# A change to a kernel

A Trainium2 kernel in raw Bass. Each change is traced through the code before it is run; then its result is given, and at the end why.

## The inputs

From the reference program:

~~~python
D_MODEL = 2048
BATCH = 1
SEQ = 256
DEPTH = 1
DEC_BATCH = 1
DEC_SEQ = 32
PAST_LEN = 128
CHUNK = 64
HEAD_DIM = 64
H_A = 12
KV_A = 4
H_IDX = 8
D_IDX = 64
TOPK_MAX = 256
H_B = 10
KV_B = 2
WINDOW = 128
B_PREV = WINDOW // CHUNK
H_C = 10
C_PREV = 8
C_REACH = C_PREV * CHUNK
C_MAX_REL = 256
D_MIX = (H_A + H_B + H_C) * HEAD_DIM
D_FF = 5504
N_BUCKETS = 32
T5_MAX_DIST = 1024
EPS = 1e-6
NEG = -1e30
ATTN_SCALE = HEAD_DIM ** -0.5
IDX_SCALE = (H_IDX * D_IDX) ** -0.5
SPLIT_WIDTHS = (H_A * HEAD_DIM, KV_A * HEAD_DIM, KV_A * HEAD_DIM, H_IDX * D_IDX, D_IDX, H_IDX,
                H_B * HEAD_DIM, KV_B * HEAD_DIM, KV_B * HEAD_DIM,
                H_C * HEAD_DIM, H_C * HEAD_DIM, H_C * HEAD_DIM)
D_IN = sum(SPLIT_WIDTHS)
kernel_name = 'hybrid_streaming_encoder_step'
_drawn_inputs = setup_inputs
def setup_inputs(seed: int = 0) -> dict:
    key = jax.random.key(seed)
    ks = jax.random.split(key, 20)
    nrm = lambda k, shape, s: jax.random.normal(k, shape, jnp.float32) * s
    n_b = min(WINDOW, PAST_LEN)
    n_c = min(C_REACH, PAST_LEN)
    return {
        'x_prompt': nrm(ks[0], (BATCH, SEQ, D_MODEL), 1.0),
        'x_sample': nrm(ks[1], (DEC_BATCH, DEC_SEQ, D_MODEL), 1.0),
        'cache_a_k': nrm(ks[2], (DEPTH, DEC_BATCH, PAST_LEN, KV_A, HEAD_DIM), 1.0),
        'cache_a_v': nrm(ks[3], (DEPTH, DEC_BATCH, PAST_LEN, KV_A, HEAD_DIM), 1.0),
        'cache_a_kidx': nrm(ks[4], (DEPTH, DEC_BATCH, PAST_LEN, D_IDX), 1.0),
        'cache_b_k': nrm(ks[5], (DEPTH, DEC_BATCH, n_b, KV_B, HEAD_DIM), 1.0),
        'cache_b_v': nrm(ks[6], (DEPTH, DEC_BATCH, n_b, KV_B, HEAD_DIM), 1.0),
        'cache_c_k': nrm(ks[7], (DEPTH, DEC_BATCH, n_c, H_C, HEAD_DIM), 1.0),
        'cache_c_v': nrm(ks[8], (DEPTH, DEC_BATCH, n_c, H_C, HEAD_DIM), 1.0),
        'w_in': nrm(ks[9], (DEPTH, D_MODEL, D_IN), D_MODEL ** -0.5),
        'w_out': nrm(ks[10], (DEPTH, D_MIX, D_MODEL), D_MIX ** -0.5),
        'qk_norm': 1.0 + nrm(ks[11], (DEPTH, 6, HEAD_DIM), 0.01),
        'sinks': nrm(ks[12], (DEPTH, H_B), 0.5),
        'c_rel_bias': nrm(ks[13], (DEPTH, 2 * C_MAX_REL + 1, H_C), 0.1),
        't5_rel_bias': nrm(ks[14], (N_BUCKETS, H_A + H_B), 0.1),
        'norm_gains': 1.0 + nrm(ks[15], (DEPTH, 3, D_MODEL), 0.01),
        'w_ffn_gate': nrm(ks[16], (DEPTH, 2, D_MODEL, D_FF), D_MODEL ** -0.5),
        'w_ffn_up': nrm(ks[17], (DEPTH, 2, D_MODEL, D_FF), D_MODEL ** -0.5),
        'w_ffn_down': nrm(ks[18], (DEPTH, 2, D_FF, D_MODEL), D_FF ** -0.5),
    }
def setup_inputs(seed=0):
    import zlib
    import numpy as np
    out = dict(_drawn_inputs(seed))
    spreads = {}
    factors = {'qk_norm': 5.254, 'sinks': 8.0, 'c_rel_bias': 7.729, 't5_rel_bias': 4.903}
    for name, (base, spread) in spreads.items():
        noise = np.random.default_rng([zlib.crc32(name.encode()), seed]).standard_normal(out[name].shape)
        drawn = base * np.exp(spread * noise) if base else spread * noise
        out[name] = __import__('jax').numpy.asarray(drawn.astype(out[name].dtype))
    for name, factor in factors.items():
        out[name] = (out[name] * factor).astype(out[name].dtype)
    return out
~~~

## The kernel

This version passes the check below. Parts that the changes do not touch are left out, as marked.

~~~python
from contextlib import ExitStack
import numpy as np
import concourse.bass as bass
from concourse import mybir
ALU = mybir.AluOpType
ACT = mybir.ActivationFunctionType
AX_X = mybir.AxisListType.X
F32 = mybir.dt.float32
F32R = mybir.dt.float32r
P = 128
HD = 64
CHUNK = 64
# ... lines 13 to 30 left out
def in_columns():
# ... lines 32 to 40 left out
    strips = [whole(qi + i * P) for i in range(4)] + [whole(ki)] + [whole(ka + i * P) for i in range(4)] + [whole(kb), whole(vb)]
    for i in range(5):
        strips += [whole(kc + i * P), whole(qc + i * P), heads(qb + i * HD, qb + (5 + i) * HD), whole(vc + i * P)]
    for i in range(3):
        strips += [heads(qa + (s * 6 + i) * HD, qa + (s * 6 + 3 + i) * HD) for s in range(2)]
    return np.concatenate(strips)
# ... lines 47 to 54 left out
class Phase:
    def __init__(self, name, strips, tiles, n0, ld0, **more):
        self.name, self.strips, self.tiles, self.n0, self.ld0 = name, strips, tiles, n0, ld0
        self.more = more
def plan_phases(d_tiles, f_tiles):
    phases, n, ld = [], 0, 0
    thirds = [f_tiles - 2 * (f_tiles // 3), f_tiles // 3, f_tiles // 3]
    def add(name, strips, tiles, **more):
        nonlocal n, ld
        phases.append(Phase(name, strips, tiles, n, 0 if name == "wo" else ld, **more))
        n += strips
        ld += 0 if name == "wo" else strips
    for ffn in range(2):
        f0 = 0
        for t, size in enumerate(thirds):
            add("up", 2 * size, d_tiles, ffn=ffn, f0=f0, size=size, first=t == 0)
# ... lines 71 to 81 left out
def encoder_step(nc, x, cak, cav, caki, cbk, cbv, cck, ccv, w_in, w_out, qk_norm, sinks, c_bias, t5_bias,
# ... lines 83 to 85 left out
    D = w_out.shape[0]
    PAST = cav.shape[2]
    D_FF = w_gate.shape[1]
    NT = T_P + T_S
    DT, FT = D // P, D_FF // P
# ... lines 91 to 94 left out
    phases = plan_phases(DT, FT)
    thirds = [p.more["size"] for p in phases if p.name == "up"][:3]
    ctx = ExitStack()
    with ctx:
        def sb(name, shape, dt=F32, scope=ctx):
            return scope.enter_context(nc.sbuf_tensor(name, shape, dt))
        def sem(name):
            return ctx.enter_context(nc.semaphore(name))
        x_room = sb("gains_and_x", [P, 3 * DT + DT * NT])
        g_cols = x_room[:, 0:3 * DT]
        xT = x_room[:, 3 * DT:3 * DT + DT * NT].rearrange("p (k n) -> p k n", n=NT)
# ... lines 106 to 115 left out
        h_hi, h_lo, _ = right_sides("h_hi_and_lo", DT)
        raw = [sb(f"raw{s}", [P, 16, P]) for s in range(2)]
        w_hi = [sb(f"w_hi{s}", [P, 16, P], F32R) for s in range(2)]
        w_lo = [sb(f"w_lo{s}", [P, 16, P], F32R) for s in range(2)]
# ... lines 120 to 134 left out
        table_first = sb("table_first", [P, 3])
        warm = gu_room[:, 0:512]
# ... lines 137 to 146 left out
        with ExitStack() as scope:
            x_sq = sb("x_sq", [P, DT, NT], F32, scope)
# ... lines 149 to 196 left out
        bank_m = psum[7]
        vec_dram = nc.dram_tensor("bias_vectors", (H_A + H_B, VEC), F32, kind="Internal").ap()
        ld = [sem("strip_loaded0"), sem("strip_loaded1")]
        ld_wo = [sem("wo_strip_loaded0"), sem("wo_strip_loaded1")]
        ld_half = [sem("wo_half_strip_loaded0"), sem("wo_half_strip_loaded1")]
        hi_rdy = sem("w_hi_ready")
        lo_rdy = sem("w_lo_ready")
        used = sem("strip_multiplied")
        evac = sem("product_read")
        part_used = sem("wo_strip_half_multiplied")
        x_in = [sem(f"x_piece_loaded{c}") for c in range(5)]
        t5_in = sem("t5_table_and_places_loaded")
        small_in = sem("small_inputs_loaded")
        cache_in = sem("key_caches_loaded")
# ... lines 211 to 228 left out
        hlo_rdy = sem("h_lo_ready")
# ... lines 230 to 279 left out
        def first_no(i):
            return sum(k.stop < DT for _, k in FIRST[:i + 1])
# ... lines 282 to 291 left out
        def strip_no(ph, j, s):
            return j * 2 + (ph.n0 + s)
        def buf(ph, s):
            return (ph.n0 + s) % 2
        def raw_tile(ph, j, s):
            n = strip_no(ph, j, s)
            return raw_second[s] if isinstance(n, int) and n in (2, 3) else raw[buf(ph, s)]
        def strip_landed(eng, ph, j, s):
            n = strip_no(ph, j, s)
# ... lines 301 to 303 left out
            eng.wait_ge(ld[buf(ph, s)], j * 32 + ((ph.ld0 + s) // 2 * 32 - 32))
        def half_tiles(ph, half):
            return (slice(0, 8), slice(8, ph.tiles))[half ^ (ph.name == "wo")]
        def following(ph, j, s):
            if ph.name == "prep" and j * 2 + s == ph.strips - 1:
# ... lines 309 to 311 left out
            if isinstance(j, int) and j == ph.strips // 2 - 1 and ph.name != "prep":
                return (ph.next, 0, 0) if ph.next else None
            return ph, j + 1, 0
        def bodies(eng, ph, body, peel_first=False, strips=2):
            count = ph.strips // strips
# ... lines 317 to 319 left out
            with eng.Fori(start, count - 1) as i:
# ... lines 321 to 373 left out
        def run_outputs(v):
            group, part = divmod(v - 2, 3)
            return [group * 6 + u for u in ((0, 1), (2,), (3, 4, 5))[part]] if v >= 2 else []
# ... lines 377 to 390 left out
        def split_no(ph, j, s, half):
            if ph.name == "wo" and isinstance(j, int) and j == 1:
                return strip_no(ph, 1, 0) * 2 + (1 + s + 2 * half)
            return strip_no(ph, j, s) * 2 + (half + 1)
# ... lines 395 to 401 left out
        def _(sp):
            def pieces(ph, j, s):
                half = [slice(0, 8), slice(8, ph.tiles)]
# ... lines 405 to 413 left out
                return [(raw_tile(ph, j, s)[:, k, :], w[bass.ds(row, P), k, :]) for k in half]
            def load(ph, j, s, what=None, landed=None):
                n = strip_no(ph, j, s)
                if isinstance(n, int) and n in (4, 5):
                    sp.wait_ge(lo_rdy, (n - 3) * 2)
                elif not (isinstance(n, int) and n < 4):
                    sp.wait_ge(lo_rdy, n * 2 - 2)
                for dst, src in what or pieces(ph, j, s):
                    sp.dma_start(dst, src).then_inc(landed or ld[buf(ph, s)], 16)
            for ph in phases:
                if ph.name in ("up", "down"):
                    first = 1 if ph.n0 == 0 else 0
                    if first:
                        for i, (s, k) in enumerate(FIRST):
                            if s == 0:
                                cols = slice(3 * DT + k.start * NT if i else 0, 3 * DT + k.stop * NT)
                                sp.dma_start(x_room[:, cols], x[:, cols]).then_inc(x_in[x_piece(i)], 16)
                            sp.dma_start(raw[s][:, k, :], (w_gate, w_up)[s][0][0:P, k, :]).then_inc(first_in[i], 16)
                        load(ph, 1, 0, landed=second_in[0])
                        load(ph, 1, 1, landed=second_in[1])
                        for c in range(2):
                            sp.dma_start(qk_cols[c * HD:(c + 1) * HD, :], qk_norm).then_inc(small_in, 16)
                        sp.dma_start(sink_rows[:, :, :].rearrange("p a b -> p (a b)"), bass.AP(sinks.tensor, 0, [[0, P], [1, H_B]])).then_inc(small_in, 16)
                        sp.dma_start(kt_a[:, :, T_P:T_P + PAST], cak.rearrange("(t p) k -> p t k", p=P)).then_inc(cache_in, 16)
                        for c in range(2):
                            sp.dma_start(kt_i[c * HD:(c + 1) * HD, T_P:T_P + PAST], caki).then_inc(cache_in, 16)
                        sp.dma_start(kt_b[:, T_P:T_P + PAST], cbk).then_inc(cache_in, 16)
                        sp.dma_start(kc_cache[:, :, :], cck.rearrange("(t p) k -> p t k", p=P)).then_inc(cache_in, 16)
                        sp.dma_start(v_a[:, 2, :], cav[0, 0].rearrange("t h d -> t (h d)")).then_inc(vcache_in, 16)
                        sp.dma_start(v_b[:, 2, :], cbv[0, 0].rearrange("t h d -> t (h d)")).then_inc(vcache_in, 16)
                        load(ph, 2, 0)
                        load(ph, 2, 1)
                    with sp.Fori(3 * first, ph.strips // 2) as j:
                        load(ph, j, 0)
                        load(ph, j, 1)
                elif ph.name == "prep":
                    for t in range(ph.strips):
                        load(ph, t // 2, t % 2)
                elif ph.name in ("cb", "a"):
                    with sp.Fori(0, ph.strips // 2) as j:
                        load(ph, j, 0)
                        load(ph, j, 1)
                else:
                    for j in range(2):
                        for s in range(2):
                            load(ph, j, s, landed=ld_wo[s])
                    for half in range(2):
                        for s in range(2):
                            sp.wait_ge(lo_rdy, split_no(ph, 1, s, half))
                            dst, src = pieces(ph, 2, s)[1 - half]
                            sp.dma_start(dst, src).then_inc((ld_half if half == 0 else ld_wo)[s], 16)
                    with sp.Fori(3, ph.strips // 2) as j:
                        for s in range(2):
                            load(ph, j, s, landed=ld_wo[s])
            sp.wait_ge(evac, phases[-1].n0 + DT)
            sp.dma_start(yt[(DT - 1) * P:DT * P, P:NT], y_t[1][:, P:NT]).then_inc(y_out[1], 16)
# ... lines 470 to 474 left out
        def _(pe):
            def products(ph, j, s, rhs, ks, n, first_k, last_k, when=None, bank=None):
                for k in ks:
# ... lines 478 to 480 left out
                    b = buf(ph, s)
                    out = (bank or bank_w[b])[:, 0:NT].rearrange("p (i s) -> p i s", s=2)
                    pe.matmul(out, w_hi[b][:, k, :], hi, start=(k == first_k), stop=False)
                    pe.matmul(out, w_hi[b][:, k, :], lo, start=False, stop=False)
                    mm = pe.matmul(out, w_lo[b][:, k, :], hi, start=False, stop=(k == last_k))
                return mm
            def strip(ph, j, s, rhs, when=None, part=(0, None)):
                n = strip_no(ph, j, s)
                a, b = part[0], part[1] or ph.tiles
# ... lines 490 to 496 left out
                if a < 8:
                    if a == 0 or isinstance(n, int) and n == 2:
                        pe.wait_ge(lo_rdy, n * 2 + 1)
                    mm = products(ph, j, s, rhs, range(a, min(b, 8)), n, 0, ph.tiles - 1, when, bank)
                if b > 8:
                    if a <= 8:
                        pe.wait_ge(lo_rdy, n * 2 + 2)
# ... lines 504 to 517 left out
            def x_norm(index):
                pe.wait_ge(acc_rdy, DT * (index + 1))
# ... lines 520 to 541 left out
            def settled():
                pe.sem_inc(pe_passed, 1)
            def scores(U, r, b, q, kt, paired):
                if not (paired and b == 1) and not (isinstance(U, int) and U < 1):
                    pe.wait_ge(s_add, U)
                if r == 2:
                    settled()
                for c in range(2):
                    half = slice(c * HD, (c + 1) * HD)
                    mm = pe.matmul(bank_s[c][:, b * T_P:b * T_P + NKEY[r]], q[half, FULL[r]],
                                   kt[half, KEY0[r]:KEY0[r] + NKEY[r]], start=True, stop=True)
                mm.then_inc(qk_done, 1)
            def turn_p(U, r, b, slot):
# ... lines 555 to 558 left out
                if r == 2:
                    settled()
# ... lines 561 to 587 left out
            def attention(body, turn, piece, sums):
# ... lines 589 to 601 left out
                def pv(u):
                    p, r = divmod(u, 3)
                    if u == 0:
                        pe.wait_ge(m_free, turn + 1)
# ... lines 606 to 608 left out
                turn_rows(turn, z_v_wide, P)
# ... lines 610 to 629 left out
            def last_bodies():
                order = [11, 12, 13, 14, 15, 8, 9, 10, 6, 7, 0, 3, 1, 4, 2, 5]
                def wo(j, s, first, last):
                    ph, ks = phase["wo"], order[first:last]
                    n, bank = strip_no(ph, j, s), wo_bank(j, s)
                    if first == 0:
                        if isinstance(j, int) and j == 2:
                            pe.wait_ge(evac, strip_no(ph, 0, s) + 1)
                        elif bank is None:
# ... lines 639 to 643 left out
                        pe.wait_ge(lo_rdy, split_no(ph, j, s, 0))
                    def when(k):
                        if k == order[8]:
                            pe.wait_ge(lo_rdy, split_no(ph, j, s, 1))
# ... lines 648 to 651 left out
                def piece(v):
                    j, k = divmod(v, 3)
                    if v < 9:
                        a, b = (0, 11, 22, 32)[k:k + 2]
                        for s in range(2):
                            lo, hi = max(a - 16 * s, 0), min(b - 16 * s, 16)
                            if lo < hi:
                                strip(phase["a"], j, s, h_rhs, part=(lo, hi))
# ... lines 660 to 718 left out
                with pe.Fori(3, phase["wo"].strips // 2) as j:
                    wo(j, 0, 0, 16)
                    wo(j, 1, 0, 16)
            def prep_items(step):
                for it in PREP_ITEMS.get(step, []):
                    if it[0] == "n":
                        head_sum(misc_no[it], norm_no[it])
                    elif it[0] == "v":
                        tile, strips = {"va0": (2, 8), "va1": (3, 9), "vb": (9, 11)}[it[1]]
                        pe.wait_ge(evac, phase["prep"].n0 + strips)
# ... lines 729 to 737 left out
                    elif it[0] == "i":
# ... lines 739 to 743 left out
                        for c in range(2):
                            half = slice(c * HD, (c + 1) * HD)
                            mm = pe.matmul(psum[2 + u % 2 * 2 + c][0:ROWS[r], 0:NKEY[r]],
                                           z_prep[half, 4 + t, TOK[r]], kt_i[half, KEY0[r]:KEY0[r] + NKEY[r]],
                                           start=True, stop=True)
                        mm.then_inc(iq_done, 1)
            def keep_warm(count):
                for _ in range(count):
                    pe.matmul(bank_m[:, :], warm[:, 0:P], warm, start=True, stop=True)
# ... lines 753 to 755 left out
            def first_pair(ph):
                for i, (s, ks) in enumerate(FIRST):
                    if i == 3:
                        t5_vectors()
                    if ks.stop < DT:
                        pe.wait_ge(first_lo, first_no(i))
                    else:
                        pe.wait_ge(lo_rdy, 2 * s + 2)
                    def when(k, s=s):
                        if s == 0:
                            pe.wait_ge(hlo_rdy, k + 1)
                    mm = products(ph, 0, s, h_rhs, range(ks.start, ks.stop), s, 0, DT - 1, when, early_bank(s))
                    if ks.stop == DT:
# ... lines 769 to 773 left out
            def h_when(index):
                def when(k):
                    pe.wait_ge(hlo_rdy, DT * index + k + 1)
                return when
            gated = 0
            for ph in phases:
                if ph.name == "up":
                    if ph.n0 == 0:
                        first_pair(ph)
                        strip(ph, 1, 0, h_rhs)
                        strip(ph, 1, 1, h_rhs)
                        pe.wait_ge(cache_in, 16 * 5)
                        x_norm(0)
                        strip(ph, 2, 0, h_rhs)
                        strip(ph, 2, 1, h_rhs)
                    elif ph.more["first"]:
                        strip(ph, 0, 0, h_rhs, h_when(2))
                        x_norm(2)
                        strip(ph, 0, 1, h_rhs)
                    with pe.Fori(3 if ph.n0 == 0 else 1 if ph.more["first"] else 0, ph.strips // 2) as j:
                        strip(ph, j, 0, h_rhs)
                        strip(ph, j, 1, h_rhs)
                elif ph.name == "down":
# ... lines 797 to 801 left out
                            pe.wait_ge(gul_rdy, g + last + 1)
                    with pe.Fori(0, ph.strips // 2) as j:
                        strip(ph, j, 0, gu_rhs, gu_when)
                        strip(ph, j, 1, gu_rhs, gu_when)
                    gated += ph.tiles
                elif ph.name == "prep":
                    strip(ph, 0, 0, h_rhs, h_when(1))
                    x_norm(1)
                    strip(ph, 0, 1, h_rhs)
                    for t in range(2, ph.strips):
                        strip(ph, t // 2, t % 2, h_rhs)
                        prep_items(t)
                    pe.wait_ge(vcache_in, 32)
                elif ph.name == "cb":
# ... lines 816 to 845 left out
        def _(act):
            act.dma_start(t5_rows[:, :], t5_bias).then_inc(t5_in, 16)
            act.dma_start(hot[:, :], onehot).then_inc(t5_in, 16)
            def split(at, halves=(0, 1)):
                if at is None:
                    return
                ph, j, s = at
                n = strip_no(ph, j, s)
                if 0 in halves:
                    if ph.name == "wo" and isinstance(j, int) and j == 2:
                        act.wait_ge(ld_half[s], 16)
                    elif ph.name == "wo":
                        act.wait_ge(ld_wo[s], wo_landed(j))
                    else:
                        strip_landed(act, ph, j, s)
                    if ph.name == "wo" and isinstance(j, int) and j in (1, 2):
                        act.wait_ge(part_used, 2 * j + (s - 1))
                    elif not (isinstance(n, int) and n < 2):
                        act.wait_ge(used, n - 1)
                if 1 in halves and ph.name == "wo" and isinstance(j, int) and j in (1, 2):
                    if j == 2:
                        act.wait_ge(ld_wo[s], wo_landed(j))
                    act.wait_ge(used, n - 1)
                for half in halves:
                    k = half_tiles(ph, half)
                    b = buf(ph, s)
                    if isinstance(n, int) and n == 2 and half == 0:
                        act.activation(w_hi[b][:, 0:4, :], raw_tile(ph, j, s)[:, 0:4, :], ACT.Copy).then_inc(second_hi, 1)
                        k = slice(4, 8)
                    act.activation(w_hi[b][:, k, :], raw_tile(ph, j, s)[:, k, :], ACT.Copy).then_inc(hi_rdy, 1)
            def h_tile(index, j):
                H = j + DT * index
# ... lines 878 to 880 left out
            def h_upper(index, j):
                act.activation(h_hi[:, j, :, :], two_rows(xT[:, j, :]), ACT.Copy, scale=g_cols[:, bass.ds(j + index * DT, 1)]).then_inc(hhi_rdy, 1)
            def x_norm(index):
# ... lines 884 to 887 left out
                act.activation(sd_x[:, :], bank_m[:, 0:NT], ACT.Sqrt, bias=eps[:, :]).then_inc(m_free, 1)
# ... lines 889 to 891 left out
            def deviation(m, q):
# ... lines 893 to 895 left out
                act.activation(sd[:, 0:NT], misc_bank(m)[:, 0:NT], ACT.Sqrt, bias=eps[:, :]).then_inc(m_free, 1)
            def set_deviation(m, b, keys, pairs):
# ... lines 898 to 908 left out
                act.activation(sd[:, 0 if keys else c0:c1], misc_bank(m)[:, 0 if keys else c0:c1], ACT.Sqrt, bias=eps[:, :])
                c0, c1 = NT + 8 + 2 * pairs[0], NT + 8 + 2 * pairs[-1] + 2
                act.activation(sd[0:T_S, c0:c1], misc_bank(m)[0:T_S, c0:c1], ACT.Sqrt, bias=eps[0:T_S, :]).then_inc(m_free, 1)
            def place_v(m, v, cols):
                act.wait_ge(m_done, m + 1)
                act.activation(v[:, 0:2, cols], misc_bank(m)[:, 0:2 * P].rearrange("p (t c) -> p t c", t=2), ACT.Copy)
                act.activation(v[0:T_S, 3, cols], misc_bank(m)[0:T_S, 2 * P:3 * P], ACT.Copy).then_inc(m_free, 1)
# ... lines 916 to 925 left out
            def copy_t(U, u, turned=None):
# ... lines 927 to 931 left out
                if r < 2:
                    k = 4 - 2 * r
                    a = act.activation(p_t[r][:, 0:k, :], pt[:, 0:k, :], ACT.Copy)
                else:
                    act.activation(p_t[r][:, 0:2, 0:T_S], pt[:, 0:2, 0:T_S], ACT.Copy)
                    a = act.activation(p_t[r][0:T_S, 2:4, 0:T_S], pt[0:T_S, 2:4, 0:T_S], ACT.Copy)
                a.then_inc(c_done, 1)
            def out_hi(U, p, tile):
                act.wait_ge(pv_done, U + (3 * p + 3))
                act.activation(o_hi[:, tile, :, :], two_rows(bank_o[:, 0:NT]), ACT.Copy).then_inc(ohi_rdy, 1)
            def prep_items(step):
                for it in PREP_ITEMS.get(step, []):
# ... lines 944 to 952 left out
                    elif it[0] == "w":
                        act.wait_ge(m_done, misc_no[it] + 1)
                        act.activation(w_tok[:, 0:2, :], misc_bank(misc_no[it])[:, 0:2 * H_IDX].rearrange("p (t c) -> p t c", t=2), ACT.Copy)
                        act.activation(w_tok[0:T_S, 2, :], misc_bank(misc_no[it])[0:T_S, 2 * H_IDX:3 * H_IDX], ACT.Copy).then_inc(m_free, 1)
# ... lines 957 to 966 left out
            def attention_pairs(body, turn, splits, tiles, sums):
                U = body * 6
                for j in range(4):
                    if j == 0:
# ... lines 971 to 973 left out
                        place_v(turn, v_c, slice(0, P))
# ... lines 975 to 1014 left out
            def first_piece(i):
# ... lines 1016 to 1020 left out
                ins = act.activation(w_hi[s][:, k, :], raw[s][:, k, :], ACT.Copy)
                if k.stop < DT:
                    ins.then_inc(first_hi, 1)
                else:
                    ins.then_inc(hi_rdy, 2)
                if s == 0:
                    for t in range(k.start + 1, k.stop):
                        h_upper(0, t)
            def x_squares(half):
                k = slice(8 * half, 8 * half + 8)
                act.activation(x_sq[:, k, :], xT[:, k, :], ACT.Square).then_inc(x_sq_rdy, 1)
            act.wait_ge(warm_rdy, 1)
            act.activation(table_first[:, :], warm[:, 0:3].bitcast(F32), ACT.Copy)
            act.wait_ge(pads_rdy, PADS)
            for i in range(len(FIRST)):
                first_piece(i)
            for ph in phases:
                if ph.name == "up":
                    F0 = sum(p.more["size"] for p in phases[:phases.index(ph)] if p.name == "up")
                    def body(j, ph=ph, F0=F0):
                        F = j + F0
                        n = strip_no(ph, j, 0)
                        begin = isinstance(n, int) and n == 0
                        if begin:
                            split((ph, 1, 0))
                            x_squares(0)
                            split((ph, 1, 1))
                            x_squares(1)
                            split((ph, 2, 0))
                            x_norm(0)
                            split((ph, 2, 1))
                        elif isinstance(n, int) and n == 2:
                            split((ph, 3, 0))
                        elif not (isinstance(n, int) and n == 4):
                            split(following(ph, j, 0))
                            if ph.more["first"] and isinstance(j, int) and j == 0:
                                x_norm(2 * ph.more["ffn"])
                        act.wait_ge(evac, n + 1)
# ... lines 1059 to 1064 left out
                        act.activation(gu_hi[:, j, :, :], two_rows(gu[:, :]), ACT.Copy).then_inc(guh_rdy, 1)
                    bodies(act, ph, body, peel_first=3 if ph.n0 == 0 else ph.more["first"])
                elif ph.name == "down" or ph.name == "wo":
                    index = 1 if ph.name == "down" else 2
                    h_after = ph.name == "wo" or (ph.more["last"] and ph.more["ffn"] == 0)
                    final = ph.next is None
# ... lines 1071 to 1073 left out
                    def body(j, ph=ph, index=index, h_after=h_after, final=final):
                        for s in range(2):
# ... lines 1076 to 1091 left out
                            if h_after:
                                act.wait_ge(evac, strip_no(ph, j, s) + 1)
                                h_tile(index, j * 2 + s)
                    bodies(act, ph, body, peel_first=3 if ph.name == "wo" else final)
                    if final:
                        act.wait_ge(y_half, 1)
                        act.dma_start(yt[(DT - 1) * P:DT * P, 0:P], y_t[1][:, 0:P]).then_inc(y_out[1], 16)
                elif ph.name == "prep":
# ... lines 1100 to 1105 left out
                    for t in range(2, ph.strips):
                        split(following(ph, t // 2, t % 2))
                        prep_items(t)
                elif ph.name == "cb":
# ... lines 1110 to 1118 left out
                    with act.Fori(2, 4) as i:
# ... lines 1120 to 1123 left out
            act.wait_ge(y_out[0], DT // 2 * 16)
            act.wait_ge(y_out[1], DT // 2 * 16 + 16)
        @block.vector
        def _(dve):
# ... lines 1128 to 1132 left out
            def split(at, halves=(0, 1)):
                if at is None:
                    return
                ph, j, s = at
                n = strip_no(ph, j, s)
                for half in halves:
                    k = half_tiles(ph, half)
                    b = buf(ph, s)
                    if isinstance(n, int) and n == 2 and half == 0:
                        dve.wait_ge(second_hi, 1)
                        dve.tensor_tensor(w_lo[b][:, 0:4, :], raw_tile(ph, j, s)[:, 0:4, :], w_hi[b][:, 0:4, :].bitcast(F32), ALU.subtract)\
                           .then_inc(second_lo, 1)
                        k = slice(4, 8)
                    dve.wait_ge(hi_rdy, split_no(ph, j, s, half))
                    dve.tensor_tensor(w_lo[b][:, k, :], raw_tile(ph, j, s)[:, k, :], w_hi[b][:, k, :].bitcast(F32), ALU.subtract)\
                       .then_inc(lo_rdy, 1)
            def h_tile(index, j):
                H = j + DT * index
                dve.wait_ge(sqx_rdy, H + (1 - DT))
# ... lines 1152 to 1154 left out
                dve.scalar_tensor_tensor(h_lo[:, j, :, :], two_rows(xT[:, j, :]), g_cols[:, bass.ds(j + index * DT, 1)],
                                         h_hi[:, j, :, :].bitcast(F32), ALU.mult, ALU.subtract).then_inc(hlo_rdy, 1)
# ... lines 1157 to 1192 left out
            def smax(kind, body, u):
# ... lines 1194 to 1228 left out
                else:
# ... lines 1230 to 1235 left out
                    dve.tensor_tensor(snk[b][0:m, :], nmax[b][0:m, :], ns, ALU.subtract).then_inc(mx_rdy, 1)
# ... lines 1237 to 1250 left out
            def out_lo(body, p, tile):
                dve.wait_ge(ohi_rdy, body * 2 + (p + 1))
                dve.tensor_tensor(o_lo[:, tile, :, :], two_rows(bank_o[:, 0:NT]), o_hi[:, tile, :, :].bitcast(F32), ALU.subtract).then_inc(olo_rdy, 1)
# ... lines 1254 to 1268 left out
                out_lo(body, 1, tiles[1])
            def last_bodies():
                dve.wait_ge(mask_rdy, 3)
                def unit(g):
                    return ("cb" if g < 6 else "a"), 4 + g // 6, g % 6
                def part(x, half):
                    split(run_strip(x), (half,))
                def scales(m, p, body):
                    set_inverses(m, body, False, (p,))
                def whole(j, t):
                    dve.wait_ge(qn_rdy, j * 2 + (9 + t))
                    read(phase["a"].n0 + j * 2 + t, buf(phase["a"], t), z_q[t][:, :]).then_inc(evac, 1)
                for v in range(12):
                    j, k = divmod(v, 3)
                    g0, g1 = run_scored(v)
                    if k == 0 and j:
                        scales(MISC_A0 + 2 * j - 1, 0, j + 4)
                    smax(*unit(g0))
                    if k == 1 and j:
                        scales(MISC_A0 + 2 * j, 1, j + 4)
                    smax(*unit(g1))
                    if k < 2 and j:
                        out_lo(j + 3, k, run_tile(j + 3, k))
                    if k == 2 and 0 < j < 3:
                        part(2 * j + 2, 1)
                    if k and j < 3:
                        whole(j, k - 1)
                    inverse(*unit(g0))
                    if k == 0 and j:
                        part(2 * j + 1, 1)
                    inverse(*unit(g1))
                    if v == 0:
                        part(2, 0)
                    elif v == 1:
                        part(2, 1)
                    elif k == 1 and j < 3:
                        part(2 * j + 2, 0)
                    elif k == 2 and j < 3:
                        part(2 * j + 3, 0)
                    elif k:
                        split((phase["wo"], 1, k - 1), (0,))
                for p in range(2):
                    out_lo(7, p, run_tile(7, p))
            def prep_items(step):
                for it in PREP_ITEMS.get(step, []):
# ... lines 1314 to 1335 left out
            def top_keys(r, first, last):
                m, n, rounds = ROWS[r], NKEY[r], (K_P if r < 2 else K_S) // 8
                acc = idx_acc[r][0:m, :]
                if first == 0:
# ... lines 1340 to 1343 left out
                for _ in range(first, last):
# ... lines 1345 to 1348 left out
            dve.memset(warm.bitcast(F32), 1.0).then_inc(warm_rdy, 1)
# ... lines 1350 to 1355 left out
            def first_piece(i):
                s, k = FIRST[i]
                def lower(t):
                    dve.wait_ge(hhi_rdy, t + 1)
                    dve.scalar_tensor_tensor(h_lo[:, t, :, :], two_rows(xT[:, t, :]), g_cols[:, t:t + 1], h_hi[:, t, :, :].bitcast(F32),
                                             ALU.mult, ALU.subtract).then_inc(hlo_rdy, 1)
                if s == 0:
                    lower(k.start)
                if k.stop < DT:
                    dve.wait_ge(first_hi, first_no(i))
                else:
                    dve.wait_ge(hi_rdy, 2 * s + 2)
                ins = dve.tensor_tensor(w_lo[s][:, k, :], raw[s][:, k, :], w_hi[s][:, k, :].bitcast(F32), ALU.subtract)
                if k.stop < DT:
                    ins.then_inc(first_lo, 1)
                else:
                    ins.then_inc(lo_rdy, 2)
# ... lines 1373 to 1375 left out
            def x_sums():
# ... lines 1377 to 1379 left out
                dve.tensor_tensor(sumsq[:, :], x_sq[:, 0, :], x_sq[:, 1, :], ALU.add).then_inc(acc_rdy, DT)
            def place_others():
                dve.wait_ge(t5_done, 1)
                dve.tensor_copy(vec_t5[:, :], bank_o[0:H_A + H_B, 0:VEC]).then_inc(t5_rdy, 1)
                dve.wait_ge(small_in, 16 * 3)
                link(dve.tensor_scalar(neg_sinks[:, :, :].rearrange("p a b -> p (a b)"), sink_rows[:, :, :].rearrange("p a b -> p (a b)"),
                                       -1.0, None, ALU.mult))
            for i in range(len(FIRST)):
                first_piece(i)
            for ph in phases:
                if ph.name == "up":
                    F0 = sum(p.more["size"] for p in phases[:phases.index(ph)] if p.name == "up")
                    def body(j, ph=ph, F0=F0):
                        F = j + F0
                        n = strip_no(ph, j, 0)
                        later = not (isinstance(F, int) and F == 0)
                        if isinstance(n, int) and n == 0:
                            split((ph, 1, 0))
                            split((ph, 1, 1))
                            x_sums()
                            split((ph, 2, 0))
                            x_norm(0, 0)
                            read(0, 0, g_act[:, :]).then_inc(evac, 1)
                            read(1, 1, u_act[:, :]).then_inc(evac, 1)
                            split((ph, 2, 1))
                            place_others()
                        else:
                            if not (isinstance(n, int) and n in (2, 4)):
                                split(following(ph, j, 0))
                            if ph.more["first"] and isinstance(j, int) and j == 0:
                                x_norm(2 * ph.more["ffn"], ph.n0)
                            if later:
                                dve.wait_ge(sig_rdy, F)
                            read(n, buf(ph, 0), g_act[:, :]).then_inc(evac, 1)
# ... lines 1414 to 1417 left out
                            if later:
                                dve.wait_ge(gu_rdy, F)
                            read(n + 1, buf(ph, 1), u_act[:, :]).then_inc(evac, 1)
                        dve.wait_ge(evac, n + 2)
                        dve.wait_ge(sig_rdy, F + 1)
                        if later:
                            dve.wait_ge(gul_rdy, F)
                            dve.wait_ge(guh_rdy, F)
                        dve.tensor_tensor(gu[:, :], g_sig[:, :], u_act[:, :], ALU.mult).then_inc(gu_rdy, 1)
                        dve.wait_ge(gu_rdy, F + 1)
                        dve.wait_ge(guh_rdy, F + 1)
                        dve.tensor_tensor(gu_lo[:, j, :, :], two_rows(gu[:, :]), gu_hi[:, j, :, :].bitcast(F32), ALU.subtract).then_inc(gul_rdy, 1)
                    bodies(dve, ph, body, peel_first=3 if ph.n0 == 0 else ph.more["first"])
                elif ph.name in ("down", "wo"):
                    index = 1 if ph.name == "down" else 2
                    factor = 0.5 if ph.name == "down" else 1.0
                    h_after = ph.name == "wo" or (ph.more["last"] and ph.more["ffn"] == 0)
                    done = 1 if ph.name == "down" and ph.more["ffn"] == 0 else 2 if ph.name == "wo" else 3
                    dve.wait_ge(hlo_rdy, DT * done)
# ... lines 1437 to 1441 left out
                    final = ph.next is None
                    def body(j, ph=ph, index=index, factor=factor, h_after=h_after, final=final):
                        for s in range(2):
                            n = strip_no(ph, j, s)
# ... lines 1446 to 1454 left out
                            src = (wo_bank(j, s) if early else None) or bank_w[buf(ph, s)]
                            if final and isinstance(d, int) and d == DT - 1:
                                dve.scalar_tensor_tensor(dst[:, 0:P], bank_w[buf(ph, s)][:, 0:P], factor, xT[:, d, 0:P], ALU.mult, ALU.add)\
                                   .then_inc(y_half, 1)
                                dve.scalar_tensor_tensor(dst[:, P:NT], bank_w[buf(ph, s)][:, P:NT], factor, xT[:, d, P:NT], ALU.mult, ALU.add)\
# ... lines 1460 to 1471 left out
                        if early and j == 0:
                            split((ph, 2, 0), (0,))
                            dve.wait_ge(evac, strip_no(ph, 0, 1) + 1)
# ... lines 1475 to 1477 left out
                elif ph.name == "prep":
                    def body(j, ph=ph):
                        n = strip_no(ph, j, 0)
# ... lines 1481 to 1483 left out
                        read(n, buf(ph, 0), z_prep[:, 4 + j * 2, :]).then_inc(evac, 1)
                        split(following(ph, j, 1))
                        read(n + 1, buf(ph, 1), z_prep[:, 4 + j * 2 + 1, :]).then_inc(evac, 1)
# ... lines 1487 to 1490 left out
                    b = buf(ph, 0)
                    read(n, b, zw, rows=slice(HD, HD + H_IDX))
                    for copy in range(2):
                        for cols, first in ((slice(0, T_P), 0), (slice(T_P, NT), T_P + PAST)):
                            dst = kt_i[copy * HD:(copy + 1) * HD, first:first + cols.stop - cols.start]
# ... lines 1496 to 1498 left out
                    for t in range(5, ph.strips):
                        split(following(ph, t // 2, t % 2))
                        dst = z_prep[:, t - 5 if t < 9 else t - 1, :]
                        read(ph.n0 + t, buf(ph, t % 2), dst).then_inc(evac, 1)
                        dve.wait_ge(evac, ph.n0 + t + 1)
                        prep_items(t)
                elif ph.name == "cb":
                    zs = [z_k, z_q[0], z_q[1], z_v]
                    for t in range(4):
                        split(following(ph, t // 2, t % 2))
                        read(ph.n0 + t, buf(ph, t % 2), zs[t][:, :]).then_inc(evac, 1)
                        dve.wait_ge(evac, ph.n0 + t + 1)
                        prep_items(11 + t)
                    def body(i, ph=ph):
                        n = i * 4 + ph.n0
                        m = i * MISC_CB + (MISC_CB0 - MISC_CB)
                        def whole(t):
# ... lines 1516 to 1521 left out
                            read(n + t, buf(ph, t % 2), zs[t][:, :]).then_inc(evac, 1)
# ... lines 1523 to 1527 left out
                    with dve.Fori(2, 4) as i:
# ... lines 1529 to 1533 left out
        def _(pool):
# ... lines 1535 to 1537 left out
                               pattern=[[-1, P]], channel_multiplier=1).then_inc(consts, 1)
            pool.wait_ge(consts, 1)
            for pad in (z_v_wide[:, NT:WIDE], q_wide[0][:, NT:WIDE], q_wide[1][:, NT:WIDE], p_t[2][:, 2:4, 0:T_S],
                        v_a[:, 3, :], v_b[:, 3, :], v_c[:, 3, :]):
                pool.memset(pad, 0.0).then_inc(pads_rdy, 1)
            def settled():
                pool.sem_inc(pool_passed, 1)
            pool.wait_ge(hlo_rdy, DT)
            for src, dst in ((cbv, sbv), (ccv, scv)):
                pool.dma_start(dst[0, 0, 0:P - T_S], src[0, 0, T_S:P]).then_inc(misc_out, 16)
            for src, dst in ((cbk, sbk), (cck, sck)):
                pool.dma_start(dst[:, 0:P - T_S], src[:, T_S:P]).then_inc(misc_out, 16)
            pool.wait_ge(cache_in, 16 * 5)
            pool.wait_ge(small_in, 16 * 3)
            pool.wait_ge(t5_rdy, 1)
            pool.dma_start(vec_dram[0:H_A + H_B, :], vec_t5[:, :]).then_inc(vec_out, 16)
            pool.wait_ge(vec_out, 16)
            def windows(first, step, count, apart):
                return bass.AP(vec_dram.tensor, first * VEC, [[step * VEC, count], [1, P], [apart * VEC, 2], [1, T_P]])
# ... lines 1557 to 1559 left out
            def load_bias(kind, at, p, body):
                if not (isinstance(body, int) and body == 0):
                    pool.wait_ge(s_add, body * 6 + (3 * p - 3))
                    settled()
                pool.dma_start(bias_rev[p][:, :, :], win[kind][at]).then_inc(bias_ld[p], 16)
                if kind in "bc":
                    pool.wait_ge(bias_ld[p], body * 16 + 16)
                    settled()
                    if kind == "b":
                        pool.memset(bias_rev[p][CHUNK:P, :, T_P - CHUNK:T_P], NEG).then_inc(window_msk, 1)
                        pool.wait_ge(window_msk, body + 1)
                        settled()
                    pool.memset(bias_rev[p][0:CHUNK, :, 0:CHUNK], NEG).then_inc(bias_rdy, 1)
                    pool.wait_ge(bias_rdy, body * 2 + (p + 1))
                    settled()
            def place_c_cache(i):
                pool.tensor_copy(kt_c[:, T_P:T_P + PAST], kc_cache[:, i, :]).then_inc(kc_rdy, 1)
                pool.wait_ge(kc_rdy, i + 1)
                settled()
                pool.dma_start(v_c[:, 2, :], ccv_t[:, bass.ds(i * P, P)]).then_inc(vc_ld, 16)
            ccv_t = ccv[0, 0].rearrange("t h d -> t (h d)")
            def place_q(b, p, n_done, number, gain):
                z = z_q[p]
                square(z, 1 + p, n_done, number)
                if not (isinstance(b, int) and b == 0):
                    pool.wait_ge(qk_done, b * 6 + (3 * p - 3))
                    settled()
                pool.tensor_scalar(q_n[p][:, :], z[:, :], qk_cols[:, gain:gain + 1], ATTN_SCALE, ALU.mult, ALU.mult).then_inc(qn_rdy, 1)
                pool.wait_ge(qn_rdy, b * 2 + (p + 1))
                settled()
            def key_squares(b, n_done):
                pool.wait_ge(evac, n_done)
                settled()
                pool.tensor_tensor(sq_set[0], z_k[:, :], z_k[:, :], ALU.mult).then_inc(key_sq, 1)
                pool.wait_ge(key_sq, b * 2 + 1)
                settled()
                pool.tensor_copy(key_hi, sq_set[0]).then_inc(key_sq, 1)
                pool.wait_ge(key_sq, b * 2 + 2)
                settled()
                pool.tensor_tensor(key_lo, sq_set[0], key_hi.bitcast(F32), ALU.subtract).then_inc(set_sq, 1)
                pool.wait_ge(set_sq, set_squares(b, 0))
                settled()
            def square(z, which, n_done, number):
                pool.wait_ge(evac, n_done)
                settled()
                pool.tensor_tensor(sq_set[which], z[:, :], z[:, :], ALU.mult).then_inc(set_sq, 1)
                pool.wait_ge(set_sq, number)
                settled()
            def store_v(m, v, cols, prompt, sample, first):
                pool.wait_ge(m_free, m + 1)
                settled()
                pool.dma_start(prompt.rearrange("(t p) c -> p t c", p=P), v[:, first:2, cols]).then_inc(v_out, 16)
                pool.dma_start(sample, v[0:T_S, 3, cols]).then_inc(v_out, 16)
            def store_k(kt, prompt, sample, first):
                pool.dma_start(prompt, kt[:, first:T_P]).then_inc(k_out, 16)
                pool.dma_start(sample, kt[:, T_P + PAST:KEYS]).then_inc(k_out, 16)
            flat = lambda x: x[0, 0].rearrange("t h d -> t (h d)")
            def store_c(m, i):
# ... lines 1618 to 1620 left out
                settled()
# ... lines 1622 to 1628 left out
            a_ph = next(p for p in phases if p.name == "a")
            for step in range(5, 15):
# ... lines 1631 to 1636 left out
                for it in PREP_ITEMS[step]:
                    if it[0] == "v":
                        store_v(misc_no[it], *v_place(it[1]))
                    if it[0] == "k":
# ... lines 1641 to 1644 left out
                        settled()
                        store_k(*k_place(it[1]))
            def attend(body, nxt, at, turn, project):
                U, b = body * 6, body + 1
                if project == "cb":
                    key_squares(b, b * 4 + (cb.n0 + 1))
                if turn is not None:
                    store_c(turn, body)
                if nxt:
                    load_bias(nxt[0], at, 0, b)
                if project == "cb":
                    place_q(b, 0, b * 4 + (cb.n0 + 2), set_squares(b, 1), 4)
                    place_q(b, 1, b * 4 + (cb.n0 + 3), set_squares(b, 2), 2)
                elif project == "a":
                    place_q(b, 0, b * 2 + (a_ph.n0 - 10 + 1), a_squares(b, 0), 0)
                if nxt and nxt[0] == "c":
                    pool.wait_ge(pv_done, U + 3)
                    settled()
                    place_c_cache(at)
                if nxt:
                    load_bias(nxt[1], at, 1, b)
                if project == "a":
                    place_q(b, 1, b * 2 + (a_ph.n0 - 10 + 2), a_squares(b, 1), 0)
            attend(0, ("c", "b"), 1, MISC_CB0, "cb")
            with pool.Fori(1, 4) as i:
                attend(i, ("c", "b"), i + 1, i * MISC_CB + MISC_CB0, "cb")
            attend(4, ("a0", "a1"), 0, MISC_A0, "a")
            with pool.Fori(5, 7) as i:
# ... lines 1673 to 1724 left out
~~~

## The check

Each version is built for the chip and then run in the instruction-level simulator with its race detector on. The run must end, and the outputs must be finite and agree with the reference within bounds. A version can fail by a data race, a semaphore race, a deadlock, NaN or inf, wrong values, a read of memory that it has not written, or a refusal by the build. The simulator fills memory that was never written with NaN and refuses most reads of bytes that still belong to an earlier tile.

## Change 1, to the kernel above

~~~diff
--- before.py
+++ after.py
@@ -201,6 +201,7 @@
         ld_half = [sem("wo_half_strip_loaded0"), sem("wo_half_strip_loaded1")]
         hi_rdy = sem("w_hi_ready")
         lo_rdy = sem("w_lo_ready")
+        pool_lo = sem("w_lo_half_made_by_pool")
         used = sem("strip_multiplied")
         evac = sem("product_read")
         part_used = sem("wo_strip_half_multiplied")
@@ -1273,6 +1274,9 @@
                     return ("cb" if g < 6 else "a"), 4 + g // 6, g % 6
                 def part(x, half):
                     split(run_strip(x), (half,))
+                def by_pool(number):
+                    dve.wait_ge(pool_lo, number)
+                    dve.sem_inc(lo_rdy, 1)
                 def scales(m, p, body):
                     set_inverses(m, body, False, (p,))
                 def whole(j, t):
@@ -1289,21 +1293,20 @@
                     smax(*unit(g1))
                     if k < 2 and j:
                         out_lo(j + 3, k, run_tile(j + 3, k))
-                    if k == 2 and 0 < j < 3:
-                        part(2 * j + 2, 1)
                     if k and j < 3:
                         whole(j, k - 1)
                     inverse(*unit(g0))
                     if k == 0 and j:
                         part(2 * j + 1, 1)
                     inverse(*unit(g1))
-                    if v == 0:
-                        part(2, 0)
-                    elif v == 1:
-                        part(2, 1)
-                    elif k == 1 and j < 3:
+                    if v == 1:
+                        by_pool(1)
+                        by_pool(2)
+                    elif k == 1 and 0 < j < 3:
                         part(2 * j + 2, 0)
                     elif k == 2 and j < 3:
+                        if j:
+                            by_pool(j + 2)
                         part(2 * j + 3, 0)
                     elif k:
                         split((phase["wo"], 1, k - 1), (0,))
@@ -1572,6 +1575,15 @@
                     pool.memset(bias_rev[p][0:CHUNK, :, 0:CHUNK], NEG).then_inc(bias_rdy, 1)
                     pool.wait_ge(bias_rdy, body * 2 + (p + 1))
                     settled()
+            def remainder(j, half, number):
+                ph, n = a_ph, strip_no(a_ph, j, 0)
+                k, b = half_tiles(ph, half), buf(ph, 0)
+                pool.wait_ge(hi_rdy, split_no(ph, j, 0, half))
+                settled()
+                pool.tensor_tensor(w_lo[b][:, k, :], raw[b][:, k, :], w_hi[b][:, k, :].bitcast(F32), ALU.subtract)\
+                    .then_inc(pool_lo, 1)
+                pool.wait_ge(pool_lo, number)
+                settled()
             def place_c_cache(i):
                 pool.tensor_copy(kt_c[:, T_P:T_P + PAST], kc_cache[:, i, :]).then_inc(kc_rdy, 1)
                 pool.wait_ge(kc_rdy, i + 1)
@@ -1650,13 +1662,19 @@
                     key_squares(b, b * 4 + (cb.n0 + 1))
                 if turn is not None:
                     store_c(turn, body)
+                if project == "a" and turn is not None:
+                    remainder(1, 0, 1)
                 if nxt:
                     load_bias(nxt[0], at, 0, b)
                 if project == "cb":
                     place_q(b, 0, b * 4 + (cb.n0 + 2), set_squares(b, 1), 4)
                     place_q(b, 1, b * 4 + (cb.n0 + 3), set_squares(b, 2), 2)
                 elif project == "a":
+                    if turn is not None:
+                        remainder(1, 1, 2)
                     place_q(b, 0, b * 2 + (a_ph.n0 - 10 + 1), a_squares(b, 0), 0)
+                    if turn is None:
+                        remainder(body - 3, 1, body - 2)
                 if nxt and nxt[0] == "c":
                     pool.wait_ge(pv_done, U + 3)
                     settled()
~~~

### Trace

1. The diff, hunk by hunk.
- New semaphore `pool_lo`.
- `by_pool(number)` on the Vector queue waits for `pool_lo` and then does `sem_inc(lo_rdy, 1)`.
- The Vector `last_bodies` loses `part(2j+2, 1)` at k == 2, and `part(2, 0)` and `part(2, 1)` at v = 0 and 1. It gains `by_pool(1)` and `by_pool(2)` at v = 1, and `by_pool(j + 2)` at v = 5 and 8.
- `remainder(j, half, number)` on Pool reads `raw[b]` and `w_hi[b]`, writes `w_lo[b]`, always through `a_ph`, and increments `pool_lo`.
- `attend` calls it with (1,0,1) and (1,1,2) in the body that has `turn`, and with (body-3, 1, body-2) where `turn is None`.

2. Do the counts of `pool_lo` meet? Body 4 is `attend(4, ("a0","a1"), 0, MISC_A0, "a")`, giving numbers 1 and 2. The loop `pool.Fori(5, 7)` gives bodies 5 and 6. Its call line is left out, but the evac target of `place_q`, `b * 2 + (a_ph.n0 - 10 + 1)` with b = 6 and 7, gives n0+3 and n0+5. These are the strips of "a" at j = 1 and 2, so project "a" belongs to these bodies. With no turn they give numbers 3 and 4. The Vector side waits for 1, 2 (v=1), 3 (v=5) and 4 (v=8). The counts match.

3. Does `lo_rdy` keep its total? Removed: (2,0), (2,1), (4,1), (6,1), four increments. Added: four `by_pool`. The order of numbers is 2·0, 2·1, then part(3,0) at v=2, part(3,1) at v=3, part(4,0) at v=4, by_pool(3) and part(5,0) at v=5, part(5,1) at v=6, part(6,0) at v=7, by_pool(4) and part(7,0) at v=8. The order by strip and half is preserved.

4. Can the sequencer's `sem_inc` overtake an earlier Vector increment of `lo_rdy`? The Trainium skill's PSUM page says a sequencer-only instruction waits only for dispatch of prior engine work. Before by_pool(3) stands part(4,0) at v=4, and then smax, `whole` and inverse of v=5. An inverse needs sums made from the new `mx_rdy`, which comes from a Vector instruction behind part(4,0) in a strict FIFO. The wait lines of `inverse` are left out, so this is likely but not shown. The same holds for by_pool(4) after part(6,0).

5. Is the operand legal? `tensor_tensor` subtract on Pool uses only SBUF tensors, and Pool already does this for `key_lo`. No PSUM is touched. Raw, `w_hi` and `w_lo` have 128 partitions. Cross-core staleness does not arise, because each lane reads its own partition, and the hi/raw producers are waited for through `hi_rdy`.

6. Body 4: `remainder(1, 0, 1)`. Strip n = a.n0+2. `half_tiles(a_ph, 0)` is slice(0,8). The wait is `hi_rdy >= 2n+1`. ACT made that half after `used >= n-1`, so the previous user of the `w_lo` buffer is finished. Half 1 gives slice(8,16) and 2n+2. SP reloads the raw buffer only after `lo_rdy >= n*2-2` for its own n, which counts the by_pool increments. `raw[b]` agrees with `raw_tile`, since only strips 2 and 3 of the whole kernel use `raw_second`. These two transfers are sound.

7. Body 5: `remainder(2, 1, 3)`: strip a.n0+4, slice(8,16), wait 2n+2. The Vector engine did slice(0,8) in part(4,0). The halves are disjoint and together cover 16 tiles. Sound.

8. Body 6: `remainder(3, 1, 4)`. How many strips has "a"? `in_columns` appends for 3 values of i two strips each, so six, and j runs over 0..2. j = 3 therefore names number a.n0+6, which is wo.n0, the strip (wo, 0, 0). The replaced work was part(6,1). Its neighbour in the run is `split((phase["wo"], 1, k - 1), (0,))` at j = 3, so run strips 6 and 7 are (wo, 0, 0) and (wo, 0, 1), although `run_strip` itself is left out. The number, the wait 2·wo.n0+2 and the buffer (same parity, since 6 is even) all agree.

9. Do the tiles agree? `half_tiles` returns `(slice(0, 8), slice(8, ph.tiles))[half ^ (ph.name == "wo")]`. For wo, half 1 gives index 0, slice(0,8), and half 0 gives slice(8,16). `remainder` passes `ph = a_ph`, so half 1 gives index 1, slice(8,16). The ISA write in body 6 thus covers `w_lo[b][:, 8:16, :]`. PE's order confirms the wo arrangement: `order = [11, 12, 13, 14, 15, 8, 9, 10, 6, ...]`, with half 0 awaited for the first eight and half 1 at `order[8]`.

10. Who writes `w_lo[b][:, 0:8, :]` for (wo, 0, 0)? part(6,0) at v=7 writes 8:16. part(6,1) is gone. Pool writes 8:16. So tiles 0:8 still hold the residuals of (a, 2, 0), and PE multiplies them by the output tiles. The bytes are finite and were written earlier, so there is no NaN. The result of output tile 0 is wrong by about the size of the F32R residual on eight k tiles. The exact bound of the check is not printed, but the kernel pays three matmuls per tile to keep that residual.

11. Is the second write of 8:16 ordered with the Vector write? Vector at v=7: smax, `whole(2, 0)` (evac a.n0+5), inverses, then part(6,0) on `w_lo[b][:, 8:16]`. Pool in body 6: `place_q` p=0 waits evac a.n0+5, which comes before part(6,0), and `qk_done >= 39`, a PE count. Then it waits `hi_rdy >= 2n+2`, an ACT increment. ACT's wo branch for j = 0 waits the load and `used >= n-1`, and for half 1 nothing further. None of these waits names `lo_rdy`. Only ACT's own place in its stream, left out, could put its half 1 behind a Vector result later than part(6,0).

12. Is it ordered with PE's read of 8:16? PE waits `lo_rdy >= split_no(ph, j, s, 0)` = 2n+1, met by part(6,0) alone, and then reads `w_lo[b][:, 11..15, 8..10]`. The Pool write is reported only at 2n+2, through by_pool(4). PE waits for that number only at `order[8]`, after the first eight reads. Another path is `qn_rdy` of p=1 in body 7, issued after the remainder and needed for later scores. The pieces for v >= 9 are left out, but the printed waits give the reads no order against the Pool write. Write against write and read against write both appear open.

13. Could it hang? Pool in body 4 waits for `hi_rdy` of strip 2. ACT needs `used` of strip 0 of "a" (PE pieces 0 and 1), and Vector waits by_pool at v=1 after its evac of strip 0. Before remainder(1,1,2), Pool has no need of Vector work later than by_pool(2) on printed lines. No cycle is visible.

14. Weighing: bodies 4 and 5 hold. Body 6 uses the "a" half order on a wo strip. This duplicates the write of tiles 8:16 from a second engine, without order against the Vector write and PE's first eight reads, and leaves tiles 0:8 stale. The stale operand is certain on every schedule, but the values are compared only after the run, and its size is small. The unordered access is expected to be reported by the race detector during the run. Forecast: a data race on `w_lo`, with wrong values as the next candidate.

Verdict before the run: it fails with a data race (chance of passing: 6 in 100).

### Result

The version failed with a data race.

~~~text
RaceCondition: Single-core race (core 0)
WRITE(w_lo1) without proper synchronization with prior op WRITE(w_lo1) which is DVE instruction #1115, but this WRITE is only synchronized with DVE instructions through #1108.
Prior Instruction I-9414 : DVE TensorTensor wait:S[w_hi_ready]>=343 out=[dt.float32r@w_lo1_set+1024:[[2048, 128], [1, 1024]]] in=[dt.float32@raw1_set+1024:[[2048, 128], [1, 1024]], dt.float32@w_hi1_set+1024:[[2048, 128], [1, 1024]]] op=AluOpType.subtract  update:S[w_lo_ready]++1
Current Instruction I-10722 :  PL TensorTensor out=[dt.float32r@w_lo1_set+1024:[[2048, 128], [1, 1024]]] in=[dt.float32@raw1_set+1024:[[2048, 128], [1, 1024]], dt.float32@w_hi1_set+1024:[[2048, 128], [1, 1024]]] op=AluOpType.subtract  update:S[w_lo_half_made_by_pool]++1
~~~

## Trying a fix

Steps 9 and 11 found this. Vector's wait on `w_hi_ready` for 343 is strip 171, (wo, 0, 0), half 0; Pool's own write repeats `w_lo1_set+1024`, ordered after Vector only through #1108, not #1115. Body 6 needs tiles 0:8; body 5 must keep 8:16.

~~~diff
--- before.py
+++ after.py
@@ -1578,5 +1578,5 @@
             def remainder(j, half, number):
                 ph, n = a_ph, strip_no(a_ph, j, 0)
-                k, b = half_tiles(ph, half), buf(ph, 0)
+                k, b = half_tiles(ph, half ^ (j == ph.strips // 2)), buf(ph, 0)
                 pool.wait_ge(hi_rdy, split_no(ph, j, 0, half))
                 settled()
@@ -1688,5 +1688,5 @@
                 attend(i, ("c", "b"), i + 1, i * MISC_CB + MISC_CB0, "cb")
             attend(4, ("a0", "a1"), 0, MISC_A0, "a")
-            with pool.Fori(5, 7) as i:
+            for i in range(5, 7):
                 attend(i, ("a0", "a1"), i - 4, None, "a")
             pool.wait_ge(misc_out, 64)
~~~

With both bodies unrolled, `j` is a plain number, so body 6 alone flips the half and writes 0:8, disjoint from Vector's 8:16. Its wait for 344 follows the ACT half that waited for `used` of strip 169, and PE reads 0:8 only after `by_pool(4)`. The counts stay the same. The left-out loop body likely accepts plain numbers, as body 4 does. A semaphore race at the last `sem_inc` or a left-out ACT order remains possible. Chance of passing: 80 in 100.

The patched version passed the check.

The run confirms the simulator check only, since the patched version was not run on a chip. It cures the fault: Pool's body 6 now makes tiles 0:8, and body 5 keeps 8:16. All of the split between the engines stays; only the Pool loop `Fori(5, 7)` is given up, for two unrolled bodies. The try calls the loop body left out, but its own diff prints the one `attend` line. That the definitions left out above which this line reaches, such as `win` and `a_squares`, accept plain numbers was a guess, which the passing run bore out. No other printed `remainder` call leaves "a".

## Why change 1 failed

A half's number counts it in the semaphores, but its tiles depend on the phase, so a strip reached past the end of "a" needs the swap of "wo". Before the change `part` did both halves on Vector, taking phase and tiles together.

The rule that two engines' writes need an order comes from the message, and the Trainium skill's architecture overview calls unsynced access a real hazard. Here both writes compute the same subtraction, so the overlap alone may be harmless. A chip would still be harmed by the stale tiles of step 10 (not run).

The trace in hindsight. The forecast of a data race was right. Steps 8, 9 and 11 decided it.

Step 12's "`qn_rdy` of p=1 in body 7" holds only if body 7 means the attention body that the queries are for: the `Fori(5, 7)` bodies are 5 and 6, and that `place_q` runs in body 6 with b = 7.

The result settles step 11's doubt about ACT's left-out stream: it gave no sufficient order. Step 12's race with PE's reads and step 10's stale tiles were not reached by the failing run; the patched version has neither, since Vector writes 8:16 and Pool 0:8. Its pass also bears out steps 4 and 13 as far as the simulator goes: no semaphore race at `by_pool` and no deadlock. Steps 2, 4, 8, 11, 12 and 13 leaned partly on left-out lines.

To carry over. When part of a split tile is moved to another engine and the moved index runs past its phase into the next, recompute the slice with the next phase's own half order, then check that each half is written exactly once.
